# A change to a kernel

A Trainium2 kernel in Tile. Each change is traced through the code before it is run; then its result is given, and at the end why.

## The inputs

From the reference program:

~~~python
D_MODEL = 1024
BATCH = 1
SEQ = 512
DEPTH = 2
N_A = DEPTH // 2
N_B = DEPTH - N_A
HEAD_DIM = 64
CHUNK = 128
N_SG = 12
SG_WIDTH = N_SG * HEAD_DIM
DIL_PAIRS = ((128, 1), (512, 4), (2048, 16))
HEADS_PER_DIL = 4
N_DIL_HEADS = HEADS_PER_DIL * len(DIL_PAIRS)
DIL_Q_WIDTH = N_DIL_HEADS * HEAD_DIM
DIL_OUT_WIDTH = HEADS_PER_DIL * HEAD_DIM
N_MEM = 256
MEM_HEADS = 4
MEM_WIDTH = MEM_HEADS * HEAD_DIM
N_EXPERTS = 16
N_EXPERT_GROUPS = 4
EXPERTS_PER_GROUP = N_EXPERTS // N_EXPERT_GROUPS
TOP_K = 2
D_EXPERT = 1024
MOE_BLOCK = 128
ALPHA = (2 * DEPTH) ** 0.25
BETA = (8 * DEPTH) ** -0.25
LN_EPS = 1e-5
ATT_SCALE = 1.0 / math.sqrt(HEAD_DIM)
kernel_name = "yoco_gmlp_dilated_moe_trunk"
_drawn_inputs = setup_inputs
def setup_inputs(seed: int = 0) -> dict:
    key = jax.random.key(seed)
    ks = jax.random.split(key, 24)
    D = D_MODEL
    return {
        "x": _normal(ks[0], (BATCH, SEQ, D), 1.0),
        "mem": _normal(ks[1], (BATCH, N_MEM, D), 1.0),
        "w_in_a": _normal(ks[2], (N_A, D, 2 * SG_WIDTH + MEM_WIDTH), D ** -0.5),
        "w_out_a": _normal(ks[3], (N_A, SG_WIDTH + MEM_WIDTH, D), (SG_WIDTH + MEM_WIDTH) ** -0.5 * BETA),
        "sg_ln_g": 1.0 + _normal(ks[4], (N_A, SG_WIDTH), 0.02),
        "sg_ln_b": _normal(ks[5], (N_A, SG_WIDTH), 0.02),
        "sg_w": _normal(ks[6], (N_A, N_SG, CHUNK, CHUNK), 0.5 * CHUNK ** -0.5),
        "sg_b": 1.0 + _normal(ks[7], (N_A, N_SG, CHUNK), 0.1),
        "w_in_b": _normal(ks[8], (N_B, D, DIL_Q_WIDTH + MEM_WIDTH), D ** -0.5),
        "w_out_b": _normal(ks[9], (N_B, DIL_OUT_WIDTH + MEM_WIDTH, D), (DIL_OUT_WIDTH + MEM_WIDTH) ** -0.5 * BETA),
        "w_k_shared": _normal(ks[10], (D, DIL_Q_WIDTH), D ** -0.5),
        "w_v_shared": _normal(ks[11], (D, DIL_Q_WIDTH), D ** -0.5 * BETA),
        "w_mem_k": _normal(ks[12], (DEPTH, D, MEM_WIDTH), D ** -0.5),
        "w_mem_v": _normal(ks[13], (DEPTH, D, MEM_WIDTH), D ** -0.5 * BETA),
        "ln1_g": 1.0 + _normal(ks[14], (DEPTH, D), 0.02),
        "ln1_b": _normal(ks[15], (DEPTH, D), 0.02),
        "ln2_g": 1.0 + _normal(ks[16], (DEPTH, D), 0.02),
        "ln2_b": _normal(ks[17], (DEPTH, D), 0.02),
        "w_router": _normal(ks[18], (D, N_EXPERTS), D ** -0.5),
        "b_router": _normal(ks[19], (N_EXPERTS,), 0.01),
        "w_gate": _normal(ks[20], (DEPTH, N_EXPERTS, D, D_EXPERT), D ** -0.5),
        "w_up": _normal(ks[21], (DEPTH, N_EXPERTS, D, D_EXPERT), D ** -0.5),
        "w_down": _normal(ks[22], (DEPTH, N_EXPERTS, D_EXPERT, D), D_EXPERT ** -0.5 * BETA),
    }
def setup_inputs(seed=0):
    import zlib
    import numpy as np
    out = dict(_drawn_inputs(seed))
    spreads = {}
    factors = {'sg_ln_g': 8.0, 'sg_ln_b': 15.358}
    for name, (base, spread) in spreads.items():
        noise = np.random.default_rng([zlib.crc32(name.encode()), seed]).standard_normal(out[name].shape)
        drawn = base * np.exp(spread * noise) if base else spread * noise
        out[name] = __import__('jax').numpy.asarray(drawn.astype(out[name].dtype))
    for name, factor in factors.items():
        out[name] = (out[name] * factor).astype(out[name].dtype)
    return out
~~~

## The kernel

This version passes the check below. Parts that the changes do not touch are left out, as marked.

~~~python
import itertools
import math
from contextlib import ExitStack
import numpy as np
import concourse.bass as bass
import concourse.tile as tile
from concourse import mybir
from concourse._compat import with_exitstack
from concourse.bass import ds
from concourse.masks import make_identity
F32 = mybir.dt.float32
F32R = mybir.dt.float32r
BF16 = mybir.dt.bfloat16
I32 = mybir.dt.int32
U32 = mybir.dt.uint32
AF = mybir.ActivationFunctionType
OP = mybir.AluOpType
AX = mybir.AxisListType
PSUM = bass.MemoryType.PSUM
P = 128
S = 512
NT = S // P
D = 1024
KT = D // P
NE = 16
NGRP = 4
M = 256
SG = 768
NG = 12
ALPHA = 4 ** 0.25
EPS = 1e-5
SCALE = 0.125
SLOPES = [float(np.float32(2.0) ** np.float32(-8.0 * (i + 1) / 12.0)) for i in range(12)]
# ... lines 34 to 36 left out
GUESS = 0xDF0259DF - (1 << 32)
NEWTON = [3 * 2.0 ** (-2 * x / 27) for x in (13, 12, 9)]
class Carve:
    def __init__(self, buf):
        self.buf, self.n = buf, 0
    def tile(self, shape, dt=F32, **_):
        i = self.n
        self.n += math.prod(shape[1:]) * mybir.dt.size(dt) // 4
# ... lines 45 to 50 stand in the diff
        nc = tc.nc
        self.lows = 3
        self.const = ctx.enter_context(tc.tile_pool(name="const", bufs=1))
        self.ring = ctx.enter_context(tc.tile_pool(name="ring", bufs=8))
        self.ps = ctx.enter_context(tc.tile_pool(name="ps", bufs=1, space=PSUM))
        self.hbuf = tc.dram_tile([S, D], F32, name="hbuf")
# ... lines 57 to 62 stand in the diff
        return self.ps.tile([P, 512], F32, tag="sc", name=name, bufs=2)
    def tp(self, name="tp"):
        return self.ps.tile([P, 512], F32, tag="tp", name=name, bufs=2)
    def slot(self, name):
        return self.ring.tile([P, 4096], F32, tag="ring", name=name)
    def split(self, pool, raw, n=1024, bufs=2, eng=None):
        hi, lo = (v[:, :n] for v in self.parts_tiles(pool, bufs))
        self.split_to(raw, hi, lo, eng)
        return hi, lo
    def parts_tiles(self, pool, bufs):
        return (pool.tile([P, 1024], F32R, tag="wh", name="wh", bufs=bufs),
                pool.tile([P, 1024], F32R, tag="wl", name="wl", bufs=min(bufs, self.lows)))
    def split_to(self, raw, hi, lo, eng=None):
        self.hi = self.nc.scalar.activation(hi, raw, AF.Copy)
        self.sub = (eng or self.nc.vector).tensor_sub(lo, raw, hi.bitcast(F32))
    def mm3(self, out, a, b, start, stop):
# ... lines 79 to 81 left out
        self.mm = nc.tensor.matmul(out, a[1], b[0], start=False, stop=stop)
    def consts(self):
        nc, c = self.nc, self.const
        self.ident = c.tile([P, P], F32, name="ident")
        make_identity(nc, self.ident)
        self.identb = c.tile([P, P], BF16, name="identb")
        nc.vector.tensor_copy(self.identb, self.ident)
# ... lines 89 to 92 left out
        self.before = c.tile([P, P], BF16, name="before")
        nc.gpsimd.affine_select(self.before, self.ones, pattern=[[1, P]], compare_op=OP.is_ge, fill=0.0,
                                base=0, channel_multiplier=-1)
# ... lines 96 to 105 left out
        self.e_up = c.tile([P, NE], F32, name="e_up")
        nc.gpsimd.iota(self.e_up, pattern=[[1, NE]], base=0, channel_multiplier=0,
                       allow_small_or_imprecise_dtypes=True)
        self.e_dn = c.tile([P, NGRP], F32, name="e_dn")
        nc.gpsimd.iota(self.e_dn, pattern=[[-1, NGRP]], base=NGRP, channel_multiplier=0,
                       allow_small_or_imprecise_dtypes=True)
        self.wr = c.tile([P, KT, NE], F32, name="wr")
        self.ln1T = c.tile([P, 2, 2, KT], F32, name="ln1T")
        self.ln2T = c.tile([P, 2, KT], F32, name="ln2T")
        self.br = c.tile([P, NE], F32, name="br")
    def load_consts(self):
        nc, a = self.nc, self.a
        b = a["b_router"]
        for t, src in ((self.wr, a["w_router"]), (self.ln1T, a["ln1T"]), (self.ln2T, a["ln2T"]),
                       (self.br, bass.AP(tensor=b.tensor, offset=b.offset, ap=[[0, P], [1, NE]]))):
            nc.sync.dma_start(t, src)
    def bcast(self, pool, src, n, name):
# ... lines 123 to 156 stand in the diff
        def product(js, eng=None):
            pm.extend(self.acc("pm") for _ in range(2 - len(pm)))
            for j in js:
                h, l = self.split(spl, wraw(j), eng=eng)
                for m in range(2):
                    mh, ml = mhl(m)
                    for i in range(2):
                        kt, c = 2 * j + i, slice(i * 512, (i + 1) * 512)
                        self.mm3(pm[m], (mh[:, kt], ml[:, kt]), (h[:, c], l[:, c]), start=(kt == 0), stop=(kt == 7))
        def finish():
            x = self.tp("kT")
            for m in range(2):
                nc.scalar.copy(v[:, m], pm[m][:, 256:])
                nc.scalar.copy(kT[:, m], pm[m][:, :256])
                for f in range(2):
                    nc.tensor.transpose(x[:, f * M + m * P:f * M + (m + 1) * P], kT[:, m, f * P:(f + 1) * P], self.ident)
            nc.scalar.copy(kT.rearrange("p a b -> p (a b)"), x)
        return product, finish
    def mem_attention(self, pool, qT, kT, v, oh, ol, f0, buf, tiles=range(NT)):
        nc = self.nc
        for t in tiles:
            ts = slice(t * P, (t + 1) * P)
            sm = pool.tile([P, 4, 4], F32, tag="msm", name="msm", bufs=2)
            sc = [self.sc("msc") for _ in range(2)]
            o = self.sc("mo")
            for hp in range(2):
                for s in range(2):
                    r = slice(s * 64, (s + 1) * 64)
                    nc.tensor.matmul(sc[s][:, hp * M:(hp + 1) * M], qT[r, hp, ts], kT[r, hp, :], start=True, stop=True)
            for s in range(2):
                hs = slice(2 * s, 2 * s + 2)
                p = buf(0)
                nc.vector.tensor_reduce(sm[:, 0, hs], sc[s].rearrange("p (a b) -> p a b", a=2), axis=AX.X, op=OP.max)
                nc.vector.tensor_scalar(sm[:, 1, hs], sm[:, 0, hs], -SCALE, None, op0=OP.mult)
                for hp in range(2):
                    k = 2 * s + hp
                    nc.scalar.activation(p[:, hp], sc[s][:, hp * M:(hp + 1) * M], AF.Exp, scale=SCALE,
                                         bias=sm[:, 1, k:k + 1], accum_out=sm[:, 2, k:k + 1])
# ... lines 195 to 204 left out
                eng = nc.scalar.copy if s else nc.vector.tensor_copy
# ... lines 206 to 214 left out
    def rows_to_T(self, rows, hi, lo, bank=None, order=(), act=()):
        nc = self.nc
        for b in range(2):
# ... lines 218 to 220 left out
            x3 = x.rearrange("p (a b) -> p a b", a=4)
# ... lines 222 to 229 left out
    def layer_a(self):
# ... lines 231 to 238 left out
        pa, pb = (self.slot(n).bitcast(F32R) for n in ("partsa", "partsb"))
# ... lines 240 to 244 left out
        spl = es.enter_context(tc.tile_pool(name="a_spl", bufs=2))
        po = es.enter_context(tc.tile_pool(name="a_out", bufs=1))
        mo = po.tile([P, 2, 2, S], F32R, name="moa")
        gv = po.tile([P, NT * SG], F32, tag="gv", name="gv").rearrange("p (t n) -> p t n", t=NT)
        big = po.tile([P, NT * D], F32, tag="big", name="mematt")
        mh = mo.rearrange("p a b c -> p (a b c)").rearrange("p (m k n) -> p m k n", m=2, k=KT)
        with ExitStack() as em:
            pu = em.enter_context(tc.tile_pool(name="a_main", bufs=1))
            pg = em.enter_context(tc.tile_pool(name="a_gate", bufs=1))
# ... lines 254 to 263 left out
            def project(w, n, name, use, before=None):
                accs = [self.acc(name) for _ in range(NT)]
                for j in range(4):
# ... lines 267 to 271 left out
                    for t in range(NT):
                        ts = slice(t * P, (t + 1) * P)
                        for i in range(2):
                            kt = 2 * j + i
# ... lines 276 to 306 left out
            pq = [self.acc("pq") for _ in range(2)]
            for j in range(4):
                h, l = self.split(spl, w1[:, 2 * j:2 * j + 2, 256:], 512)
                for i in range(2):
                    kt = 2 * j + i
                    for f in range(2):
                        c = slice(i * 256 + f * P, i * 256 + (f + 1) * P)
                        self.mm3(pq[f], (h[:, c], l[:, c]), (xh[:, kt], xl[:, kt]), start=(kt == 0), stop=(kt == 7))
            for f in range(2):
                nc.vector.tensor_copy(qT[:, f], pq[f])
            with tc.issue_after(self.hi.ins):
                for m in range(2):
                    self.split_to(mr[:, m], mh[:, m], ml[:, m])
            product, finish = self.mem_kv(kT, v, spl, lambda j: wm[j // 2][:, j % 2 * 1024:(j % 2 + 1) * 1024],
# ... lines 321 to 327 left out
                nc.sync.dma_start(d, bass.AP(tensor=a[n].tensor, offset=a[n].offset, ap=[[0, P], [1, SG]]))
            nc.sync.dma_start(w2, a["wina"][:, 8192:12288])
            nc.sync.dma_start(w3[:, :2048], a["wina"][:, 12288:14336])
            w2, w3 = k8(w2), k8(w3[:, :2048])
            wo = [self.slot("wouta") for _ in range(2)]
# ... lines 333 to 340 stand in the diff
            self.mem_attention(pg, qT, kT, v, mo[:, 0], mo[:, 1], 0, buf)
            xr = po.tile([P, NT * D], F32, tag="big", name="xrows").rearrange("p (t d) -> p t d", t=NT)
            for t in range(NT):
                nc.sync.dma_start(xr[:, t], a["x"][t * P:(t + 1) * P, :])
            mx = po.tile([P, 2, 3, S], F32R, tag="gv", name="mix0")
            cat = [(mx[:, 0, f], mx[:, 1, f]) for f in range(3)]
            def gating(f):
                s = self.sc("sg")
                for i in range(2):
                    g = 2 * f + i
                    c = slice(g * 64, (g + 1) * 64)
                    self.mm3(s[:, i * 256:(i + 1) * 256], (sh(g), sl[:, g]), (gvh[:, :, c], gvl[:, :, c]),
                             start=True, stop=True)
                for i in range(2):
                    g = 2 * f + i
                    c = slice(g * 64, (g + 1) * 64)
                    nc.vector.scalar_tensor_tensor(
                        u[:, :, c], s[:, i * 256:(i + 1) * 256].rearrange("p (t d) -> p t d", t=NT),
                        sgb[:, g:g + 1], u[:, :, c], op0=OP.add, op1=OP.mult)
                x = self.tp("mixT")
                for t in range(NT):
                    nc.tensor.transpose(x[:, t * P:(t + 1) * P], u[:, t, f * P:(f + 1) * P], self.ident)
                nc.scalar.activation(cat[f][0], x, AF.Copy)
# ... lines 364 to 369 left out
            cat += [(mx2[:, f * S:(f + 1) * S], mx2[:, (3 + f) * S:(4 + f) * S]) for f in range(3)]
            m1 = self.slot("mem1").bitcast(F32R)
            m1 = [m1[:, i * 2048:(i + 1) * 2048].rearrange("p (m k n) -> p m k n", m=2, k=KT) for i in range(2)]
# ... lines 373 to 376 left out
        mr1 = ms[:, :2048].rearrange("p (m k n) -> p m k n", m=2, k=KT)
# ... lines 378 to 383 left out
        product, finish = self.mem_kv(self.kT1, self.v1, spl, lambda j: wm1[:, j * 1024:(j + 1) * 1024],
# ... lines 385 to 389 left out
        with tc.tile_pool(name="o_ln0", bufs=1) as pl:
            g, b = (self.bcast(pl, a[n][0], D, n) for n in ("ln1_g", "ln1_b"))
            self.out_proj_ln1(0, spl, pl, [k8(w) for w in wo], cat, (6, 7, 0, 1, 2, 3, 4, 5), xr, g, b,
                              range(2, 6), lambda: po.tile([P, NT * SG], F32, tag="gv", name="rt"), fill)
        es.close()
    def bias_tiles(self, pool):
        nc = self.nc
        r0 = pool.tile([P, 2 * P], F32, name="rel0")
        nc.gpsimd.iota(r0, pattern=[[-1, 2 * P]], base=P, channel_multiplier=1, allow_small_or_imprecise_dtypes=True)
        nc.gpsimd.affine_select(r0, r0, pattern=[[-1, 2 * P]], compare_op=OP.is_ge, fill=BIG, base=P, channel_multiplier=1)
        nc.gpsimd.affine_select(r0, r0, pattern=[[1, 2 * P]], compare_op=OP.is_ge, fill=BIG, base=0, channel_multiplier=-1)
        r1 = pool.tile([P, P], F32, name="rel1")
        nc.gpsimd.iota(r1, pattern=[[-4, P]], base=0, channel_multiplier=4, allow_small_or_imprecise_dtypes=True)
        nc.gpsimd.affine_select(r1, r1, pattern=[[-1, P]], compare_op=OP.is_ge, fill=BIG, base=0, channel_multiplier=1)
        mi = pool.tile([P, P + 1], I32, name="rel_i")
# ... lines 405 to 407 left out
        r2 = pool.tile([P, P + 1], F32, name="rel2")
        nc.vector.tensor_copy(r2, mi)
        nc.vector.tensor_scalar(r2[:, :P], r2[:, :P], r2[:, P:], BIG, op0=OP.not_equal, op1=OP.mult)
        nc.vector.tensor_add(r2[:, :P], r2[:, :P], r1)
        r2 = r2[:, :P]
        return r0, r1, r2
    def load_branch(self, g):
        c = (14336, 8192, 0)[g]
        v, qk = self.wb[g]
        n = 4096 if g == 2 else 2048
        self.nc.sync.dma_start(v[:, :n], self.a["wbr"][:, c + 4096:c + 4096 + n])
        self.nc.sync.dma_start(qk, self.a["wbr"][:, c:c + 4096])
    def load_rows(self):
        self.ys = [v[:, i * 2048:(i + 1) * 2048].rearrange("p (k d) -> p k d", k=2)
                   for v in (self.slot("yrows") for _ in range(2)) for i in range(2)]
        for t in range(NT):
            self.nc.sync.dma_start(self.ys[t], self.ybuf.rearrange("(t p k) d -> t p k d", p=P, k=2)[t])
    def layer_b(self):
        nc, tc, a = self.nc, self.tc, self.a
        es = ExitStack()
        spl = es.enter_context(tc.tile_pool(name="b_spl", bufs=2))
        with ExitStack() as em:
            pb = em.enter_context(tc.tile_pool(name="b_main", bufs=1))
            qks_tile = lambda: pb.tile([P, 4, S], F32, tag="qks", name="qks", bufs=2)
            vs_tile = lambda: pb.tile([P, NT, 256], F32, tag="vs", name="vs", bufs=2)
            flat = lambda v: v.rearrange("p a b -> p (a b)")
            def keep_x(t, zn, o):
                ts = slice(t * P, (t + 1) * P)
                hi, lo = (v[:, :, ts] for v in x2)
                late = t == 2
                v = self.hgb[:, 2 * D:3 * D].rearrange("p (k n) -> p k n", k=KT)
                g, b = self.hgb[:, :D], self.hgb[:, D:2 * D]
                def scale(eng, s):
                    yield eng.tensor_mul(o[:, s], zn[:, s], g[:, s])
                    yield eng.tensor_add(o[:, s], o[:, s], b[:, s])
                halves = [slice(0, 512), slice(512, D)]
                if t == 0:
                    list(scale(nc.gpsimd, slice(0, D)))
# ... lines 446 to 459 stand in the diff
                            kt = 4 * half + i
                            nc.scalar.activation(v[:, kt], x3[:, i], AF.Identity, scale=self.ln2T[:, 0, kt:kt + 1],
                                                 bias=self.ln2T[:, 1, kt:kt + 1])
                        x3 = v[:, ks]
# ... lines 464 to 470 stand in the diff
                    nc.sync.dma_start(self.xbuf[ts, :], o)
                if late:
# ... lines 473 to 479 stand in the diff
                self.load_branch(g)
            load(2)
            x2 = []
# ... lines 483 to 513 stand in the diff
                wv = self.wb[g][0][:, :2048].rearrange("p (k n) -> p k n", k=KT)
                perm = lambda v: v.rearrange("p (l r) -> p r l", r=nr)
                qks, vs = qks_tile(), vs_tile()
                for f, p in enumerate(feat(w, "qk", 4)):
                    eng = nc.vector.tensor_copy if f % 2 else nc.scalar.copy
                    eng(qks[:, f].rearrange("p (r l) -> p r l", r=nr), perm(p))
                va = [self.acc("va") for _ in range(2)]
                for j in range(2):
                    h, l = self.split(spl, wv[:, 4 * j:4 * j + 4])
                    for i in range(4):
                        kt = 4 * j + i
                        for b in range(NT):
                            cols = (lambda v: perm(v)[:, b, :]) if g else (lambda v: v[:, b * P:(b + 1) * P])
                            c = slice(i * 256, (i + 1) * 256)
                            self.mm3(va[b // 2][:, (b % 2) * 256:(b % 2 + 1) * 256],
                                     (cols(xh[:, kt]), cols(xl[:, kt])), (h[:, c], l[:, c]),
                                     start=(kt == 0 and b % 2 == 0), stop=(kt == 7 and b % 2 == 1))
                for i in range(2):
                    eng = nc.vector.tensor_copy if i else nc.scalar.copy
                    eng(flat(vs[:, 2 * i:2 * i + 2]), va[i])
# ... lines 534 to 538 left out
                if g == 1:
                    xr = self.slot("xrows")
                    xr = xr.rearrange("p (t d) -> p t d", t=NT)
                    nc.sync.dma_start(xr, self.xbuf.rearrange("(t p) d -> p t d", p=P))
                if g == 0:
                    self.early = [self.load_half(1, 0, i) for i in range(5)]
                for b in range(NT):
                    if g == 2:
                        self.mem_attention(pb, qT, self.kT1, self.v1, ch, cl, 2, buf, [b])
                    self.dilated_tile(pb, g, b, qks, vs, rel[g], ch, cl, buf)
        with tc.tile_pool(name="o_ln1", bufs=1) as pl:
            g, b = (self.bcast(pl, a[n][1], D, n) for n in ("ln1_g", "ln1_b"))
# ... lines 551 to 554 left out
    def dilated_tile(self, pb, g, b, qks, vs, rel, ch, cl, buf):
# ... lines 556 to 575 left out
        for s in range(2):
# ... lines 577 to 582 left out
            mm = orow[:, 256 + s:260:2]
# ... lines 584 to 595 left out
            eng = nc.scalar.copy if s else nc.vector.tensor_copy
# ... lines 597 to 607 left out
    def mix_tile(self, pb, t, oall, ch, cl):
# ... lines 609 to 616 left out
        nc.scalar.activation(e, d, AF.Exp, scale=SCALE)
# ... lines 618 to 626 left out
        ts = slice(t * P, (t + 1) * P)
# ... lines 628 to 633 left out
    def router_weights(self, layer, pool):
# ... lines 635 to 638 left out
        part = pool.tile([P, 2, NE], F32, name="gbp")
# ... lines 640 to 645 left out
    def out_proj_ln1(self, layer, spl, pl, wo, cat, order, xr, g, b, more, buf, fill=None):
# ... lines 647 to 651 left out
        for pair in range(2):
            tiles = (2 * pair, 2 * pair + 1)
            accs = {(t, half): self.acc("att") for half in range(2) for t in tiles}
            st = {t: pl.tile([P, 2, 6], F32, tag="lst", name="lst", bufs=4) for t in tiles}
            hT = {t: pl.tile([P, KT, P], F32, tag="hT", name="hT", bufs=2) for t in tiles}
            for half in range(2):
                nj = nk // 2
                for js in [(j,) for j in range(nj - 2)] + ([(nj - 2, nj - 1)] if pair and half else [(nj - 2,), (nj - 1,)]):
                    parts = {j: self.split(spl, wo[half][:, order[2 * j]:order[2 * j] + 2]) for j in js}
                    for t in tiles:
                        ts = slice(t * P, (t + 1) * P)
# ... lines 663 to 683 left out
            for t in tiles:
                mv = pl.tile([P, 2], F32, tag="lmv", name="lmv", bufs=2)
                nc.vector.bn_aggr(mv, st[t])
                rs = self.rsqrt(pl, mv[:, 1:2])
# ... lines 688 to 691 left out
                for k in range(KT):
                    last = nc.tensor.matmul(o, hT[t][:, k], gw[:, k], start=(k == 0), stop=(k == KT - 1))
# ... lines 694 to 810 left out
        self.far = self.keep("far", [P, NT, 2])
# ... lines 812 to 863 left out
    def slots(self, pool, rank, info, n, ix, fac, tag, mask=None):
# ... lines 865 to 867 left out
        for i in range(n):
            so = self.one_hot(pool, rank(i))
            for t in range(NT):
                mm = nc.tensor.matmul(ip[:, w * i:w * (i + 1)], so[:, t], info(i, t), start=(t == 0), stop=(t == NT - 1))
# ... lines 872 to 898 left out
    def turn(self, xg, fac):
        xh = self.px.tile([P, KT, P], F32R, tag="xh", name="xh", bufs=1)
        xl = self.px.tile([P, KT, P], F32R, tag="xl", name="xl", bufs=1)
        self.rows_to_T(xg, xh, xl, self.sc)
        self.nc.scalar.activation(xg, xg, AF.Copy, scale=fac[:, 1:2])
        return xh, xl
    def ahead(self, pool):
        return lambda raw: self.ready.pop(0) if self.ready else self.split(pool, raw, bufs=4)
    def gate_up(self, pool, x, fac, weights, split):
# ... lines 908 to 911 left out
        for half in range(2):
            pgu = [self.acc("pg"), self.acc("pu")]
            for m in range(2):
                for j in range(4):
                    h, l = split(weights(half, m, j))
                    for q in range(2):
                        kt = 2 * j + q
# ... lines 919 to 927 left out
            x3 = x.rearrange("p (a b) -> p a b", a=4)
# ... lines 929 to 933 left out
        self.hgb = self.slot("ln2")
        self.load_ln2(layer, 0)
        y2 = self.slot("ylast").bitcast(F32R)
        self.yl = y2[:, :D], y2[:, D:2 * D]
        self.oT = y2[:, 2 * D:2 * D + S]
# ... lines 939 to 947 left out
    def down(self, pool, act, xg, ix, i, weights, split, nodep=None, inplace=False):
        nc, tc = self.nc, self.tc
        ah, al = act
        last = ix is None
        y = xg if inplace else self.px.tile([P, D], F32, tag="y", name="y", bufs=2)
        for half in range(2):
            pd = self.acc("pd")
            for j in range(4):
                h, l = split(weights(2, half, j))
                for q in range(2):
                    kt = 2 * j + q
# ... lines 959 to 971 left out
        st = nc.gpsimd.indirect_dma_start(out=self.ybuf,
# ... lines 973 to 985 left out
    def moe(self, layer):
        nc, tc = self.nc, self.tc
        with tc.tile_pool(name=f"moe_x{layer}", bufs=1) as px, tc.tile_pool(name=f"moe{layer}", bufs=1) as pool:
# ... lines 989 to 992 left out
            split = self.ahead(pool)
# ... lines 994 to 999 left out
            self.xg.append(pool.tile([P, D], F32, name="xg2"))
# ... lines 1001 to 1032 left out
    def overflow(self, pool, layer, scat, chunks):
        nc, tc = self.nc, self.tc
        nb = nc.values_load(self.tabi[0:1, 8:9], min_val=0, max_val=MAXB)
        with ExitStack() as cond, ExitStack() as es:
# ... lines 1037 to 1047 left out
            nc.vector.tensor_reduce(rk[:, :, 0], b, axis=AX.X, op=OP.add)
            nc.vector.tensor_scalar(rk[:, :, 0], rk[:, :, 0], self.tab[:, 1, 0:1], None, op0=OP.subtract)
            inf = pool.tile([P, NT, 6], BF16, tag="ofi", name="ofi")
            k2 = pool.tile([P, NT, 2], F32, tag="ofk", name="ofk")
            def pick(src):
                nc.vector.tensor_mul(b, src, oe[:, None, :].to_broadcast(TE))
                nc.vector.tensor_reduce(k2[:, :, 0], b, axis=AX.X, op=OP.add)
                return k2[:, :, 0]
            nc.vector.tensor_scalar(inf[:, :, 0], pick(self.o12[:, :, 1]), self.p2, None, op0=OP.add)
            nc.vector.tensor_copy(inf[:, :, 1], self.info[:, :, 0, 1])
            self.parts(inf, pick(self.gate), k2[:, :, 1])
            nc.vector.tensor_copy(inf[:, :, 5], pick(self.o12[:, :, 0]))
            ix, fac = pool.tile([P, 2, 1], I32, name="ofx"), pool.tile([P, 2, 1], F32, name="off")
            self.slots(pool, lambda i: rk, lambda i, t: inf[:, t], 1, ix, fac, "f")
            fac = fac[:, :, 0]
            def weights(c, m, j):
                t = self.px.tile([P, 1024], F32, tag="y", name="wof", bufs=2)
                src = self.a["w_moe"][layer, ds(ev, 1), c].rearrange("e p n -> (e p) n")
                nc.sync.dma_start(t, src[:, m * 4096 + j * 1024:m * 4096 + (j + 1) * 1024])
                return t
            turn = itertools.cycle(self.ready)
            def split(raw):
                part = next(turn)
                self.split_to(raw, *part)
                return part
            xg = self.xg[2]
            self.gather(ix, 0, xg)
            act = self.gate_up(pool, self.turn(xg, fac), fac, weights, split)
            self.down(pool, act, xg, ix, 0, weights, split, scat, True)
            sh = pool.tile([P, 2, 8], F32, tag="ofs", name="ofs")
# ... lines 1078 to 1125 stand in the diff
    k.consts()
    with tc.tile_pool(name="mem1", bufs=1) as mem1:
        k.kT1, k.v1 = (mem1.tile([P, 2, M], F32, name=n) for n in ("kT1", "v1"))
        k.layer_a()
        k.moe(0)
        k.layer_b()
    k.lows = 4
    k.moe(1)
    with tc.tile_pool(name="comb", bufs=1) as pool:
# ... lines 1135 to 1151 stand in the diff
def halves(w):
    k, n = w.shape
    return w.reshape(k // P, P, n // 512, 512).transpose(1, 2, 0, 3)
def layout(i):
    i = {k: np.asarray(v) for k, v in i.items()}
    x, wa, wb = i["x"][0], i["w_in_a"][0], i["w_in_b"][0]
    o = {"x": x, "xT": tile_k(x.T)}
    o["memT"] = tile_k(i["mem"][0].T).reshape(P, KT, 2, P).transpose(2, 0, 1, 3)
    pieces = [wa[:, 768:1280], wa[:, 1280:1792], wa[:, 0:512], wa[:, 512:768]]
    o["wina"] = np.concatenate([tile_k(p).reshape(P, -1) for p in pieces], 1)
    o["w_mem"] = np.stack([np.concatenate([tile_k(i["w_mem_k"][l]), tile_k(i["w_mem_v"][l])], 2).reshape(P, -1)
                           for l in range(2)])
    o["w_out_a"] = halves(i["w_out_a"][0]).reshape(P, -1)
    o["w_out_b"] = halves(i["w_out_b"][0]).reshape(P, -1)
# ... lines 1166 to 1169 left out
    for g in (2, 1, 0):
        c = slice(g * 256, (g + 1) * 256)
        branch.append(np.concatenate([tile_k(w[:, c]) for w in (wb, i["w_k_shared"])], 2).reshape(P, -1))
        branch.append(tile_k(i["w_v_shared"][:, c]).reshape(P, -1))
        if g == 2:
            branch.append(tile_k(wb[:, 768:]).reshape(P, -1))
    o["wbr"] = np.concatenate(branch, 1)
    o["ln1_g"], o["ln1_b"] = i["ln1_g"], i["ln1_b"]
    o["ln1T"] = np.stack([i["ln1_g"], i["ln1_b"]], 1).reshape(2, 2, KT, P).transpose(3, 0, 1, 2)
    o["ln2T"] = np.stack([i["ln2_g"][0], i["ln2_b"][0]]).reshape(2, KT, P).transpose(2, 0, 1)
    o["ln2_g"], o["ln2_b"] = i["ln2_g"], i["ln2_b"]
    o["w_router"], o["b_router"] = tile_k(i["w_router"]), i["b_router"]
    g, u, d = (i[n].reshape(2, NE, KT, P, 2, 512) for n in ("w_gate", "w_up", "w_down"))
    w = np.empty((2, NE, 3, P, 2, KT, 512), np.float32)
    for h in range(2):
        w[:, :, h, :, 0] = g[:, :, :, :, h].transpose(0, 1, 3, 2, 4)
        w[:, :, h, :, 1] = u[:, :, :, :, h].transpose(0, 1, 3, 2, 4)
    w[:, :, 2] = d.transpose(0, 1, 3, 4, 2, 5)
    o["w_moe"] = w.reshape(2, NE, 3, P, 8192)
    return {k: np.ascontiguousarray(v) for k, v in o.items()}
def kernel(**inputs):
    import concourse.bacc as _bacc
    from concourse.bass_utils import run_bass_kernel_spmd as _run
    nc = _bacc.Bacc("TRN2", target_bir_lowering=False, num_devices=1)
    arrays = layout(inputs)
    args = {n: nc.dram_tensor(n, v.shape, mybir.dt.from_np(v.dtype), kind="ExternalInput").ap() for n, v in arrays.items()}
    out = nc.dram_tensor("out_0_dram", (S, D), F32, kind="ExternalOutput").ap()
    with tile.TileContext(nc) as tc, ExitStack() as ctx:
        trunk(ctx, tc, args, out)
    r = _run(nc, [arrays], core_ids=[0])
    return r.results[0]["out_0_dram"].reshape(1, S, D)
~~~

## The check

Each version is built for the chip and then run in the instruction-level simulator with its race detector on. The run must end, and the outputs must be finite and agree with the reference within bounds. A version can fail by a data race, a semaphore race, a deadlock, NaN or inf, wrong values, a read of memory that it has not written, or a refusal by the build. The simulator fills memory that was never written with NaN and refuses most reads of bytes that still belong to an earlier tile. Tile gives a tile its slot at its first write; tiles of one tag take their slots in the order in which the code first writes them, while other ready work may be reordered; a deadlock over slots is found when the kernel is built.

## Change 1, to the kernel above

~~~diff
--- before.py
+++ after.py
@@ -45,6 +45,16 @@
         names = "abc"[:len(shape) - 1]
         dims = dict(zip(names[1:], shape[2:]))
         return self.buf[:, i:self.n].bitcast(dt).rearrange(f"p ({' '.join(names)}) -> p {' '.join(names)}", **dims)
+class InOrder:
+    def __init__(self, tc, eng, strict):
+        self.tc, self.eng, self.strict, self.prev = tc, eng, strict, None
+    def __getattr__(self, name):
+        def call(*args, **kw):
+            with self.tc.issue_after(self.prev) if self.prev and self.strict else ExitStack():
+                r = getattr(self.eng, name)(*args, **kw)
+            self.prev = r.ins
+            return r
+        return call
 class Trunk:
     def __init__(self, ctx, tc, a, out):
         self.tc, self.nc, self.a, self.out = tc, tc.nc, a, out
@@ -57,6 +67,10 @@
         self.ybuf = tc.dram_tile([2 * S, D], F32, name="ybuf")
         self.xbuf = tc.dram_tile([S, D], F32, name="xbuf")
         self.obuf = tc.dram_tile([2, S, 264], F32, name="obuf")
+    def in_order(self, which):
+        nc = self.nc
+        self.eng = {n: InOrder(self.tc, e, n in which)
+                    for n, e in zip("vatp", (nc.vector, nc.scalar, nc.tensor, nc.gpsimd))}
     def acc(self, name="acc"):
         return self.ps.tile([P, 512], F32, tag="acc", name=name, bufs=4)
     def sc(self, name="sc"):
@@ -123,34 +137,30 @@
         t = pool.tile([P, n], F32, tag=name, name=name, bufs=1)
         self.nc.scalar.dma_start(t, bass.AP(tensor=src.tensor, offset=src.offset, ap=[[0, P], [1, n]]))
         return t
-    def rsqrt_steps(self, t, var):
-        nc = self.nc
+    def rsqrt_steps(self, t, var, dve):
         y, v, q = (t[:, i:i + 1] for i in range(3))
-        yield nc.vector.tensor_scalar(v, var, EPS, None, op0=OP.add)
-        yield nc.vector.tensor_scalar(q.bitcast(I32), v.bitcast(I32), 1, None, op0=OP.arith_shift_right)
-        yield nc.vector.tensor_scalar(y.bitcast(I32), q.bitcast(I32), -1, GUESS, op0=OP.mult, op1=OP.add)
+        yield dve.tensor_scalar(v, var, EPS, None, op0=OP.add)
+        yield dve.tensor_scalar(q.bitcast(I32), v.bitcast(I32), 1, None, op0=OP.arith_shift_right)
+        yield dve.tensor_scalar(y.bitcast(I32), q.bitcast(I32), -1, GUESS, op0=OP.mult, op1=OP.add)
         for three in NEWTON:
-            yield nc.vector.scalar_tensor_tensor(q, y, v, y, op0=OP.mult, op1=OP.mult)
-            yield nc.vector.scalar_tensor_tensor(y, q, three, y, op0=OP.subtract, op1=OP.mult)
+            yield dve.scalar_tensor_tensor(q, y, v, y, op0=OP.mult, op1=OP.mult)
+            yield dve.scalar_tensor_tensor(y, q, three, y, op0=OP.subtract, op1=OP.mult)
     def rsqrt(self, pool, var):
         t = pool.tile([P, 3], F32, tag="rsq", name="rsq", bufs=2)
-        for _ in self.rsqrt_steps(t, var):
-            pass
+        list(self.rsqrt_steps(t, var, self.nc.vector))
         return t[:, 0:1]
-    def norm_steps(self, pool, z, zn):
-        nc = self.nc
+    def norm_steps(self, pool, z, zn, dve, act):
         st = pool.tile([P, len(z), 6], F32, tag="bnst", name="bnst", bufs=4)
         mv = pool.tile([P, 6], F32, tag="bnmv", name="bnmv", bufs=4)
         for i, v in enumerate(z):
-            yield nc.vector.bn_stats(st[:, i], v)
-        yield nc.vector.bn_aggr(mv[:, 0:2], st)
-        yield from self.rsqrt_steps(mv[:, 2:5], mv[:, 1:2])
+            yield dve.bn_stats(st[:, i], v)
+        yield dve.bn_aggr(mv[:, 0:2], st)
+        yield from self.rsqrt_steps(mv[:, 2:5], mv[:, 1:2], dve)
         rs, nmr = mv[:, 2:3], mv[:, 5:6]
-        last = nc.vector.scalar_tensor_tensor(nmr, mv[:, 0:1], -1.0, rs, op0=OP.mult, op1=OP.mult)
+        yield dve.scalar_tensor_tensor(nmr, mv[:, 0:1], -1.0, rs, op0=OP.mult, op1=OP.mult)
         n = zn.shape[-1] // len(z)
         for i, v in enumerate(z):
-            self.nact = nc.scalar.activation(zn[:, i * n:(i + 1) * n], v, AF.Identity, scale=rs, bias=nmr).ins
-        yield last
+            act.activation(zn[:, i * n:(i + 1) * n], v, AF.Identity, scale=rs, bias=nmr)
     def mem_kv(self, kT, v, spl, wraw, mhl):
         nc = self.nc
         pm = []
@@ -333,8 +343,7 @@
             for i in range(2):
                 nc.sync.dma_start(wo[i], a["w_out_a"][:, i * 4096:(i + 1) * 4096])
             for t in range(NT):
-                for _ in self.norm_steps(pg, [gv[:, t, i * 384:(i + 1) * 384] for i in range(2)], gv[:, t]):
-                    pass
+                list(self.norm_steps(pg, [gv[:, t, i * 384:(i + 1) * 384] for i in range(2)], gv[:, t], nc.vector, nc.scalar))
                 nc.vector.tensor_mul(gv[:, t], gv[:, t], lg)
                 nc.gpsimd.tensor_add(gv[:, t], gv[:, t], lb)
                 self.split_to(gv[:, t], gvh[:, t], gvl[:, t])
@@ -446,14 +455,14 @@
                 subs = []
                 for half in range(2):
                     if t % 2:
-                        yield from scale(nc.vector, halves[half])
+                        yield from scale(self.eng["v"], halves[half])
                     x = (self.tp if t % 2 else self.sc)("xt")
                     ks = slice(4 * half, 4 * half + 4)
-                    with tc.issue_after(self.zmm) if t == 0 else ExitStack():
+                    with tc.issue_after(self.eng["t"].prev) if t == 0 else ExitStack():
                         for i in range(4):
                             kt = 4 * half + i
-                            self.turned[t] = nc.tensor.transpose(x[:, i * P:(i + 1) * P],
-                                                                 (zn if late else o)[:, kt * P:(kt + 1) * P], self.ident).ins
+                            nc.tensor.transpose(x[:, i * P:(i + 1) * P], (zn if late else o)[:, kt * P:(kt + 1) * P],
+                                                self.ident)
                     x3 = x.rearrange("p (a b) -> p a b", a=4)
                     if late:
                         for i in range(4):
@@ -464,7 +473,7 @@
                     nc.scalar.activation(hi[:, ks], x3, AF.Copy)
                     subs.append((lo[:, ks], x3, hi[:, ks].bitcast(F32)))
                 for sub in subs:
-                    yield nc.vector.tensor_sub(*sub)
+                    yield self.eng["v"].tensor_sub(*sub)
                 def store():
                     if late:
                         list(scale(nc.gpsimd, slice(0, D)))
@@ -473,7 +482,6 @@
                     self.later = store
                 else:
                     store()
-            self.turned = {}
             self.wb = {}
             def load(g):
                 self.wb[g] = [self.slot("wb") for _ in range(2)]
@@ -483,31 +491,37 @@
             def x2_slots():
                 x2.extend(self.slot("x2").rearrange("p (k n) -> p k n", k=KT).bitcast(F32R) for _ in range(2))
             wq = self.wb[2][0][:, 2048:].rearrange("p (k n) -> p k n", k=KT)
-            parts = [self.split(spl, wq[:, 4 * j:4 * j + 4], eng=nc.gpsimd) for j in range(2)]
-            self.combine(pb, keep_x, "s0 b0 s1 s2 c0 r0*0 b1 s3 b2 c1+c2 b3 c3+r1*2+r0 r1 r3*4 r2 r3", x2_slots)
+            x2_slots()
+            self.in_order("v")
+            self.combine(pb, keep_x, "s0 s1 b0 c0 s2 b1 s3 b2 c1+c2 b3 c3+r1*2+r0 r1 r3*4 r2 r3")
             rel = self.bias_tiles(pb)
             xh, xl = x2
             load(1)
             load(0)
             qT = pb.tile([P, 2, S], F32, name="qTb")
-            def feat(w, name, n, parts=None):
+            def feat(w, name, n, late=None):
                 accs = [self.acc(name) for _ in range(n)]
                 kk = 8 // n
-                m = 256 if parts else S
-                for ts in (slice(i, i + m) for i in range(0, S, m)):
+                parts = {}
+                for half in range(2 if late else 1):
+                    ts = slice(half * 256, half * 256 + 256) if late else slice(0, S)
                     for j in range(n):
-                        h, l = parts[j] if parts else self.split(spl, w[:, kk * j:kk * j + kk])
+                        if j not in parts:
+                            with tc.issue_after(late[j]) if late and late[j] else ExitStack():
+                                parts[j] = self.split(spl, w[:, kk * j:kk * j + kk], eng=nc.gpsimd if late else None)
+                        h, l = parts[j]
                         for i in range(kk):
                             kt = kk * j + i
                             for f in range(n):
                                 c = slice((i * n + f) * P, (i * n + f + 1) * P)
                                 self.mm3(accs[f][:, ts], (h[:, c], l[:, c]), (xh[:, kt, ts], xl[:, kt, ts]),
-                                         start=(kt == 0 and ts.start == 0), stop=(kt == 7 and ts.stop == S))
+                                         start=(kt == 0 and half == 0), stop=(kt == 7 and ts.stop == S))
                 return accs
             buf = lambda i: pb.tile([P, 2, M], F32, tag=("mp", "mpT")[i], name="mp", bufs=3)
-            for f, p in enumerate(feat(wq, "pq", 2, parts)):
+            for f, p in enumerate(feat(wq, "pq", 2, (None, self.eng["a"].prev))):
                 nc.scalar.copy(qT[:, f], p)
-            self.later()
+            with tc.issue_after(self.sub.ins):
+                self.later()
             for g in (2, 1, 0):
                 nr = 4 if g else 1
                 w = self.wb[g][1].rearrange("p (k n) -> p k n", k=KT)
@@ -1078,48 +1092,39 @@
             nc.vector.tensor_copy(sh[:, :, :7], self.tab[:, :, 1:])
             nc.vector.tensor_copy(self.tab[:, :, :7], sh[:, :, :7])
             nc.vector.tensor_copy(self.tabi[:, 0:7], sh[0:1, 0, :7])
-    def combine(self, pool, rest, order, after=None):
+    def combine(self, pool, rest, order):
         nc, tc = self.nc, self.tc
-        if after:
-            after()
-        free = ExitStack()
-        free.enter_context(tc.issue_after(self.mm.ins))
+        dve, act, pe = self.eng["v"], self.eng["a"], self.eng["t"]
         banks = self.sc, self.tp, self.acc, self.acc
-        prev, steps = [], {}
-        def go(gen):
-            with tc.issue_after(prev[-1].ins) if prev else ExitStack():
-                prev.extend(itertools.islice(gen, 1))
+        steps = {}
         def add(t):
             z = [banks[t]("z") for _ in range(2)]
             c = slice(t * P, (t + 1) * P)
             y = [self.ys[t][:, i] for i in range(2)]
-            for i in range(2):
-                if t == 1 or i == 0:
-                    nc.scalar.activation(y[i], y[i], AF.Copy, scale=self.far[:, t, i:i + 1])
-            terms = y
-            if t != 1:
-                yield nc.vector.scalar_tensor_tensor(y[0], y[1], self.far[:, t, 1:2], y[0], op0=OP.mult, op1=OP.add)
-                terms = y[:1]
-            for i, v in enumerate(terms):
-                for half in range(2):
-                    s = slice(half * 512, (half + 1) * 512)
-                    nc.tensor.matmul(z[half], self.ident, v[:, s], start=(i == 0), stop=False)
+            act.activation(y[0], y[0], AF.Copy, scale=self.far[:, t, 0:1])
+            dve.scalar_tensor_tensor(y[0], y[1], self.far[:, t, 1:2], y[0], op0=OP.mult, op1=OP.add)
+            for half in range(2):
+                s = slice(half * 512, (half + 1) * 512)
+                with tc.issue_after(self.mm.ins) if t == 0 else ExitStack():
+                    pe.matmul(z[half], self.ident, y[0][:, s], start=True, stop=False)
             for half in range(2):
                 s = slice(half * 512, (half + 1) * 512)
                 for i in range(2):
-                    self.zmm = nc.tensor.matmul(z[half], self.oT[:, c], self.yl[i][:, s], start=False, stop=(i == 1)).ins
-            free.close()
-            steps["b", t] = steps["c", t] = self.norm_steps(pool, z, y[0])
+                    pe.matmul(z[half], self.oT[:, c], self.yl[i][:, s], start=False, stop=(i == 1))
+            steps["b", t] = steps["c", t] = self.norm_steps(pool, z, y[0], dve, act)
             steps["r", t] = rest(t, *y)
+            yield
         for part in order.split():
             runs = []
             for step in part.split("+"):
                 kind, t, n = step[0], int(step[1]), int(step[3:] or 12)
-                runs.append([add(t) if kind == "s" else steps[kind, t], 3 if kind == "b" else n])
+                if kind == "s":
+                    steps[kind, t] = add(t)
+                runs.append([steps[kind, t], 3 if kind == "b" else n])
             while any(n > 0 for _, n in runs):
                 for run in runs:
                     if run[1] > 0:
-                        go(run[0])
+                        next(run[0], None)
                         run[1] -= 1
 def trunk(ctx, tc, a, out):
     k = Trunk(ctx, tc, a, out)
@@ -1135,17 +1140,14 @@
         g, b = (lambda: k.hgb[:, :D]), (lambda: k.hgb[:, D:2 * D])
         def rest(t, zn, o):
             n = D if t < 2 else 512
+            eng = k.eng["v" if t > 1 else "p"]
             for i in range(0, D, n):
                 s = slice(i, i + n)
-                eng = tc.nc.gpsimd if t < 2 else tc.nc.vector
-                for op in (eng.tensor_mul(o[:, s], zn[:, s], k.hgb[:, s]), eng.tensor_add(o[:, s], o[:, s], k.hgb[:, D:][:, s])):
-                    if t > 1:
-                        yield op
-                if t == 3:
-                    tc.nc.sync.dma_start(out[t * P:(t + 1) * P, s], o[:, s])
-            if t < 3:
-                tc.nc.sync.dma_start(out[t * P:(t + 1) * P, :], o)
-        k.combine(pool, rest, "s0 b0 s1 s2 c0 r0 b1 s3 b2 c1+c2 r1 b3 c3+r2 r3")
+                yield eng.tensor_mul(o[:, s], zn[:, s], k.hgb[:, s])
+                yield eng.tensor_add(o[:, s], o[:, s], k.hgb[:, D:][:, s])
+                tc.nc.sync.dma_start(out[t * P:(t + 1) * P, s], o[:, s])
+        k.in_order("v")
+        k.combine(pool, rest, "s0 s1 b0 s2 c0 r0 b1 s3 b2 c1+c2 r1 b3 c3 r2 r3")
 def tile_k(w):
     k, n = w.shape
     return w.reshape(k // P, P, n).transpose(1, 0, 2)
~~~

### Trace

1. The hunks in order.
- `InOrder`: wraps an engine; a strict wrapper puts each call under `issue_after(self.prev)`; every wrapper records `prev`.
- `in_order`: builds `self.eng` for "v", "a", "t", "p".
- `rsqrt_steps`, `rsqrt`, `norm_steps`: engines become arguments; `nmr` is yielded before the activations into `zn`; tags "rsq", "bnst", "bnmv" as before.
- `layer_a`: the `norm_steps` loop becomes `list(...)`.
- `keep_x`: vector work goes through `self.eng["v"]`; the t = 0 transposes follow `self.eng["t"].prev`; PSUM tags "sc", "tp". `self.turned` is dropped.
- `layer_b`: the `wq` splits (tags "wh", "wl") move into `feat`; `x2_slots()` precedes `combine`; new order string; `self.later()` follows `self.sub`.
- `combine`: `add` loses the t = 1 path and yields once at its end; `go` and `free` go; banks "sc", "tp", "acc", "acc".
- Final `rest`: GpSimd ops yield too; the store to `out` moves into the loop; new order string.

2. Do the generators still run to their end? `norm_steps` with two z halves yields 2 + 1 + 3 + 6 + 1 = 13 times. "b" takes 3 (two `bn_stats`, `bn_aggr`). "c" has `int(step[3:] or 12)` = 12 calls: 10 yields remain, and call 11 runs the two `act.activation` writes of `zn`, then stops. So `zn` is written inside every "c" step. In `layer_a`, `list(...)` exhausts the generator. Nothing is cut short.

3. Final string "s0 s1 b0 s2 c0 r0 b1 s3 b2 c1+c2 r1 b3 c3 r2 r3". Each "b", "c", "r" follows its "s", so `steps` holds the key. Each r follows its c. For t = 0, 1: n = 1024, two yields, the store on call 3. For t = 2, 3: n = 512, four yields, stores of columns 0:512 and 512:1024 on calls 3 and 5 of 12. All 512 rows of `out` are stored, each after its `tensor_add`.

4. String in `layer_b`. `r0*0` is gone; it had n = 0 and made no call. In "c3+r1*2+r0" the rounds go c3, r1, r0. r1 takes 2 calls (first half scaled), later "r1" has 12 for the remaining 2 scale yields, 2 subs and the store: 5 calls. r0 yields twice and stores on call 3. "r3*4" stops after the second half is scaled, with half 0 already transposed; "r3" finishes. r2 sets `self.later`. Every `o` slice is scaled in program order before the transpose that reads it, and `zn` of tile t comes from ct, which precedes rt.

5. Value of z. For all t: `y[0]` = far0·y0, then `scalar_tensor_tensor` gives far1·y1 + y0. The old t = 1 path summed the same two terms on TensorE. `y[1]` keeps its raw rows until `rest` overwrites it as `o`; Tile orders that write after the vector read. The operands are those of the old t ≠ 1 line: SBUF fp32 inputs from partition 0 and a [P, 1] scalar. `z[0]` and `z[1]` are separate [128, 512] fp32 tiles, a bank each; each opens with `start=True` and closes at `stop=(i == 1)`. The sums are the same up to rounding.

6. PSUM slots: "sc" 2, "tp" 2, "acc" 4, eight banks. z0 holds both "sc", z1 both "tp", z2 and z3 all "acc". No "s" step waits on another "b" or "c". r0's first `x` needs an "sc" slot, freed by c0's activations; r1's first `x` needs "tp", freed by c1. r3's half 0 needs the "tp" slot of r1's half 0, freed by r1's `tensor_sub`, traced before r3. r2 needs r0's "sc" slots, freed by r0's subs. In the strict vector chain each freeing op stands before any op that depends on the new tile, so the chain closes no cycle.

7. `issue_after` arguments. `self.eng["t"].prev` at r0 is the last matmul of s3, the instruction `self.zmm` named before; the transposes use `nc.tensor` directly and leave it unchanged. s3 needs its vector op, which precedes c3 in the chain, and two "acc" slots that the earlier layer frees. `call` sets `prev = r.ins`; the old code took `.ins` from vector, scalar and tensor results, and `self.sub.ins` was not taken from a GpSimd result before, but it is the same `tensor_sub` return. Every added edge points at an instruction traced earlier.

8. Removed edges. `free` put all of `add(0)` on TensorE behind `self.mm`; now only the two identity matmuls carry it. The `self.oT` matmuls accumulate into `z[half]`, so Tile orders them after the `start=True` write of the same tile, and the Trainium skill page "PSUM — Partial Sum Buffer" states that matmuls start and complete in program order. `go` gave only NoSync ordering; no data wait leaves with it. The `zn` activation overwrites `y[0]`, which the identity matmul reads; `bn_stats` of z lies between them as a true dependency.

9. `feat` with `late`. n = 2, kk = 4. Half 0: j = 0 splits `wq[:, 0:4]` (1024 elements), j = 1 splits `wq[:, 4:8]`; half 1 reuses both. Two "wh" and min(2, 3) = 2 "wl" slots hold both parts at once, as before. `start` is true at kt = 0, half 0, per f, each f in its own bank; half 1 writes columns 256:512 without start. The same skill page says the start flag clears the written-bits of the whole bank and a later matmul overwrites where they are clear, so half 1 begins clean. `stop` holds at kt = 7, `ts.stop` = 512. Without `late`, `range(1)`, `ts` = 0:512 and four fresh splits match the old loop.

10. Can the moved splits deadlock? `late[1]` is `self.eng["a"].prev`, c3's last activation; the edge lands on the ScalarE Copy of `split_to`, and c3 needs nothing from that split. The accumulators "pq" wait for "acc" slots freed by c2. `self.later()` puts two GpSimd ops behind `self.sub`, the j = 1 GpSimd `tensor_sub`; its store to `xbuf` is traced before the `xr` load at g = 1. `self.hgb` is therefore released after that split, which depends only on `wq`, loaded by `load(2)` ahead of `x2`, so the ring does not cycle on it. `x2_slots()` ran at the head of `combine` before, so ring call order is unchanged. Lines 933 to 947 and 1135 to 1139 around `self.yl` and `self.ys` are partly left out.

11. Weighing. No step found a fault: counts suffice, values are unchanged, no buffer grows. The riskiest new access is the half-1 matmul into `accs[f][:, 256:512]` together with the late split; `start=(kt == 0 and half == 0)` and the `parts` cache close it. A slot deadlock from the new order strings is the remaining possibility, and steps 6 and 10 found no cycle. The version is expected to pass.

Verdict before the run: it passes the check (chance of passing: 85 in 100).

### Result

The version passed the check.

## Why change 1 passed

A near version produced NaN or inf:

~~~text
NonfiniteError: xbuf_68 has 131072 nan elements, 25%
~~~

From that version to this one (the hunks that bear on the fault; 9 others are left out):

~~~diff
--- before.py
+++ after.py
@@ -442,46 +441,46 @@
             vs_tile = lambda: pb.tile([P, NT, 256], F32, tag="vs", name="vs", bufs=2)
             flat = lambda v: v.rearrange("p a b -> p (a b)")
-            self.in_order()
-            parts = []
-            dve, act, pe, pool = (self.eng[i] for i in "vatp")
             def keep_x(t, zn, o):
                 ts = slice(t * P, (t + 1) * P)
                 hi, lo = (v[:, :, ts] for v in x2)
+                late = t == 2
+                v = self.hgb[:, 2 * D:3 * D].rearrange("p (k n) -> p k n", k=KT)
                 g, b = self.hgb[:, :D], self.hgb[:, D:2 * D]
-                half = [slice(0, 512), slice(512, D)]
                 def scale(eng, s):
                     yield eng.tensor_mul(o[:, s], zn[:, s], g[:, s])
-                    eng.tensor_add(o[:, s], o[:, s], b[:, s])
-                def turn(h):
+                    yield eng.tensor_add(o[:, s], o[:, s], b[:, s])
+                halves = [slice(0, 512), slice(512, D)]
+                if t == 0:
+                    list(scale(nc.gpsimd, slice(0, D)))
+                subs = []
+                for half in range(2):
+                    if t % 2:
+                        yield from scale(self.eng["v"], halves[half])
                     x = (self.tp if t % 2 else self.sc)("xt")
-                    for kt in range(4 * h, 4 * h + 4):
-                        pe.transpose(x[:, kt % 4 * P:(kt % 4 + 1) * P], o[:, kt * P:(kt + 1) * P], self.ident)
+                    ks = slice(4 * half, 4 * half + 4)
+                    with tc.issue_after(self.eng["t"].prev) if t == 0 else ExitStack():
+                        for i in range(4):
+                            kt = 4 * half + i
+                            nc.tensor.transpose(x[:, i * P:(i + 1) * P], (zn if late else o)[:, kt * P:(kt + 1) * P],
+                                                self.ident)
                     x3 = x.rearrange("p (a b) -> p a b", a=4)
-                    ks = slice(4 * h, 4 * h + 4)
-                    act.activation(hi[:, ks], x3, AF.Copy)
-                    return lo[:, ks], x3, hi[:, ks].bitcast(F32)
-                if t % 2 == 0:
-                    yield from scale(pool, slice(0, D))
-                    yield
-                    subs = [turn(h) for h in range(2)]
-                    yield
+                    if late:
+                        for i in range(4):
+                            kt = 4 * half + i
+                            nc.scalar.activation(v[:, kt], x3[:, i], AF.Identity, scale=self.ln2T[:, 0, kt:kt + 1],
+                                                 bias=self.ln2T[:, 1, kt:kt + 1])
+                        x3 = v[:, ks]
+                    nc.scalar.activation(hi[:, ks], x3, AF.Copy)
+                    subs.append((lo[:, ks], x3, hi[:, ks].bitcast(F32)))
+                for sub in subs:
+                    yield self.eng["v"].tensor_sub(*sub)
+                def store():
+                    if late:
+                        list(scale(nc.gpsimd, slice(0, D)))
+                    nc.sync.dma_start(self.xbuf[ts, :], o)
+                if late:
+                    self.later = store
                 else:
-                    yield from scale(dve, half[0])
-                    subs = [turn(0)]
-                    yield
-                    yield from scale(pool if t == 3 else dve, half[1])
-                    subs.append(turn(1))
-                    yield
-                for sub in subs:
-                    yield dve.tensor_sub(*sub)
-                nc.sync.dma_start(self.xbuf[ts, :], o)
-            def split_wq():
-                for j in range(2):
-                    part = self.parts_tiles(spl, 2)
-                    src = wq[:, 4 * j:4 * j + 4].rearrange("p k n -> p (k n)")
-                    act.activation(part[0], src, AF.Copy)
-                    pool.tensor_sub(part[1], src, part[0].bitcast(F32))
-                    parts.append(part)
-                    yield
+                    store()
             self.wb = {}
             def load(g):
@@ -494,5 +493,6 @@
             wq = self.wb[2][0][:, 2048:].rearrange("p (k n) -> p k n", k=KT)
             x2_slots()
-            self.combine(pb, keep_x, "s0 b0 s1 s2 c0 r0*1 b1 x0*1 s3 r0*1 x0*1 b2 c1+c2*10 r0*1 c2 r2*2 b3 r1*1+r0 r1*1 r1*2 c3 r3*1 r1*2 r3*1 r3*2 r2 r3", split_wq())
+            self.in_order("v")
+            self.combine(pb, keep_x, "s0 s1 b0 c0 s2 b1 s3 b2 c1+c2 b3 c3+r1*2+r0 r1 r3*4 r2 r3")
             rel = self.bias_tiles(pb)
             xh, xl = x2
~~~

The rule comes from the code: a step in the order string, except a "b" step, which takes 3, makes `int(step[3:] or 12)` calls of `next(run[0], None)`, and an instruction after a generator's last `yield` is traced only on one call more. A short count drops it with no error. The near version's own `combine` is among the hunks left out; the counting line is the same in the kernel before and after the change. The exposed line is `nc.sync.dma_start(self.xbuf[ts, :], o)` at the end of `keep_x`.

In the near version an odd tile yields six times (once in each `scale`, two bare `yield`, two `tensor_sub`), so the store needs call 7. Its string gives tile 1 `r1*1`, `r1*1`, `r1*2`, `r1*2`: six calls. Tiles 0, 2 and 3 each get a bare step of 12. Rows 128 to 255 of `xbuf` are never written: 128 × 1024 = 131072 elements, 25% of 512 × 1024, the figures in the message. The message names neither rows nor reader; the reader is likely the `xr` load at `g == 1`.

In this version tile 1 also yields six times (four in `scale`, two `tensor_sub`) and stores on call 7. The bare `r1` after `c3+r1*2+r0` gives 2 + 12 calls; the kernel before the change had the same bare `r1`. Tile 0 stores on call 3, tile 3 on call 7 of 16, tile 2 in `self.later()`. A chip run: not run.

The trace in hindsight. Step 4 decided it: after `r1*2`, five calls remain, the store included, and `r1` supplies 12. Steps 2 and 3 recount correctly: 13 yields; stores on call 3, or calls 3 and 5.

Step 10 is false in "depends only on `wq`": the j = 1 GpSimd `tensor_sub` also reads `hi`, written by the ScalarE Copy issued after c3's last activation. Step 10 is also false in listing lines 1135 to 1139 as partly left out around `self.yl` and `self.ys`: all five are printed in the diff, and they name neither. Step 11 calls the half-1 matmul into `accs[f][:, 256:512]` a new access; the old `feat` loop made it too, with `m = 256` and `start=(kt == 0 and ts.start == 0)`.

Step 7 guessed that a GpSimd result has `.ins`, and rested on left-out lines for the freeing of "acc" slots; step 10 did likewise for the ring. The result settles these and the slot deadlock left open in step 11, since the build completed.

To carry over. When a kernel drives generators by a string of call counts and either the string or the yields change, count each generator's yields and check that its calls sum to at least one more, so that a store after the last `yield` is traced.
